# A change to a kernel

A Trainium2 kernel in raw Bass. Each change is traced through the code before it is run; then its result is given, and at the end why.

## The inputs

From the reference program:

~~~python
D_MODEL = 1024
BATCH = 1
SEQ = 512
DEPTH = 1
RET_HEADS = 4
RET_QK_DIM = 128
RET_V_DIM = 256
RET_CHUNK = 128
RET_QK_WIDTH = RET_HEADS * RET_QK_DIM
RET_V_WIDTH = RET_HEADS * RET_V_DIM
ROPE_BASE = 10000.0
SGU_GROUPS = 4
SGU_GROUP_DIM = 256
SGU_CHUNK = 128
SGU_WIDTH = SGU_GROUPS * SGU_GROUP_DIM
IN_WIDTHS = (RET_QK_WIDTH, RET_QK_WIDTH, RET_V_WIDTH, RET_V_WIDTH, SGU_WIDTH, SGU_WIDTH, D_MODEL, D_MODEL)
IN_WIDTH = 7168
IN_SPLITS = (512, 1024, 2048, 3072, 4096, 5120, 6144)
PEER_HEADS = 8
PEER_N_KEYS = 128
PEER_N_EXPERTS = PEER_N_KEYS * PEER_N_KEYS
PEER_KEY_DIM = 256
PEER_HALF = PEER_KEY_DIM // 2
PEER_TOPK = 16
PEER_TOKEN_BLOCK = 128
N_MOD = 6
EPS = 1e-6
_first_inputs = first_inputs
_narrow_inputs = first_inputs
CHUNK = 64
GDN_HEADS = 4
GDN_DK = 128
GDN_DV = 128
CONV_W = 4
GLA_HEADS = 4
GLA_DK = 64
GLA_DV = 128
GLA_RANK = 16
GLA_NORMALIZER = 16.0
HGRN_HEADS = 4
HGRN_EXPAND = 128
HGRN_DV = 128
LB_FLOOR = 1e-30
N_EXPERTS = 16
N_GROUPS = 4
def setup_inputs(seed=0):
    out = dict(first_inputs(seed))
    for name, value in second_inputs(seed + 1).items():
        if name != "x":
            out[name + "_2"] = value
    for name, value in third_inputs(seed + 2).items():
        if name != "x":
            out[name + "_3"] = value
    return out
def setup_inputs(seed=0):
    import zlib
    import numpy as np
    out = dict(_drawn_inputs(seed))
    spreads = {}
    factors = {}
    for name, (base, spread) in spreads.items():
        noise = np.random.default_rng([zlib.crc32(name.encode()), seed]).standard_normal(out[name].shape)
        drawn = base * np.exp(spread * noise) if base else spread * noise
        out[name] = __import__('jax').numpy.asarray(drawn.astype(out[name].dtype))
    for name, factor in factors.items():
        out[name] = (out[name] * factor).astype(out[name].dtype)
    return out
~~~

## The kernel

This version passes the check below. Parts that the changes do not touch are left out, as marked.

~~~python
from collections import namedtuple
from contextlib import ExitStack, contextmanager
from itertools import count
import numpy as np
import concourse.bass as bass
from concourse import mybir
# ... lines 7 to 12 stand in the diff
P = 128
SEQ = 512
NT = SEQ // P
D = 1024
KD = D // P
BANK = 512
QUARTERS = 4
PLACES = {}
NUMBERS = count()
RETIRED = []
PIECE = KD // 2 * BANK
SLOTS = 4
ALPHA = 2.0 ** 0.25
class Core:
    pass
@contextmanager
def stage(nc, name, *signals):
    sems = [nc.alloc_semaphore(f"{name}_{s}") for s in signals]
    clear_retired(nc)
    with nc.Block(no_gpsimd_drain=True) as block:
        yield (block, *sems)
    RETIRED.extend(sems)
# ... lines 35 to 39 left out
def buffers(nc, **shapes):
    with ExitStack() as ctx:
        made = []
        for name, shape in shapes.items():
            shape, dtype = (shape, F32) if isinstance(shape, list) else shape
            made.append(place(nc, ctx, f"{name}_{next(NUMBERS)}", shape, dtype))
        yield made
def place(nc, ctx, name, shape, dtype):
# ... lines 48 to 54 left out
    half = cut.shape[1] // 2
# ... lines 56 to 58 left out
        c, half = divmod(core.loaded, 2)
# ... lines 60 to 69 left out
    first = core.taken
# ... lines 71 to 74 left out
    start, core.splits = core.splits, min(end, 2 * len(core.plan))
# ... lines 76 to 80 left out
def split_piece(nc, core, dve, c, half, cols=PIECE):
# ... lines 82 to 100 left out
def low_piece(nc, core, dve, c, half, cast, number):
    cols = core.plan[c][1][half].shape[1] * core.plan[c][1][half].shape[2]
    dve.wait_ge(cast, number)
    nc.vector.tensor_tensor(core.low[:, half, 0:cols], core.raw[:, half, 0:cols], core.high[:, half, 0:cols].bitcast(F32), ALU.subtract).then_inc(core.split[half], 1)
# ... lines 105 to 125 left out
    for _ in range(number):
        next(steps, None)
def project(nc, core, name, xT, runs, kt=KD, loads=(), beside=None, aside=None, after=None, deferred=False):
# ... lines 129 to 132 left out
    bank = lambda odd, t: core.ps[:, 4 * odd + t, :]
# ... lines 134 to 136 left out
    with stage(nc, name, "free0", "free1", "convolved", "loaded", "first_run", "var_ready", "root_ready", *aside_signals, *after_signals) as (
# ... lines 138 to 186 left out
        def _(dve):
# ... lines 188 to 195 left out
            steps = aside_dve(dve, *aside_sems) if aside is not None and aside_pe is None else iter(())
            if aside_pe is not None:
                steps = aside_dve(lambda t: bank(1 - base % 2, t))(dve, *aside_sems)
# ... lines 199 to 242 left out
        def _(act):
            convs = 0
            steps = aside_act(act, *aside_sems) if aside_act is not None else iter(())
# ... lines 246 to 287 left out
class Pace:
    def __init__(self, part, eng, sems):
        self.steps, self.done = part(eng, *sems) if part is not None else iter(()), 0
    def until(self, number):
        advance(self.steps, number - self.done)
        self.done = max(self.done, number)
    def rest(self):
        for _ in self.steps:
            pass
def turning(nc, core, y, yT, pair):
    bank = lambda n: core.ps[:, pair[n // 2 % 2] + n % 2, :]
    view = lambda n: bank(n).rearrange("p (f t) -> p f t", f=4)
    mine = lambda t: (2 * t, 2 * t + 1)
# ... lines 301 to 312 left out
    def rest(dve, t, copied, cleared):
        for n in mine(t):
            at = transposed_bank(KD, n)
            dve.wait_ge(copied, n + 1)
            nc.vector.tensor_tensor(yT[1][at], view(n), yT[0][at].bitcast(F32), ALU.subtract).then_inc(cleared, 1)
    return turn, copy, rest
PAIRED = [(0, 0), (1, 0), (0, 1), (1, 1), (2, 0), (3, 0), (2, 1), (3, 1)]
def project_along(nc, core, name, xT, runs, banks, side, kt=KD):
# ... lines 321 to 324 left out
    bank = lambda n: core.ps[:, banks[n % len(banks)], :]
    stashing = any(run[3][0] == "stash" for run in runs)
    with stage(nc, name, "freed", *[f"stashed{n}" for n in range(NT if stashing else 0)], "evacuated", "loaded", *side.signals) as (block, freed, *sems):
# ... lines 328 to 404 left out
        done = nc.vector.scalar_tensor_tensor(out[:, back:], u[:, 0:SEQ - back], tap(width - 1 - back), out[:, back:], ALU.mult, ALU.add)
# ... lines 406 to 415 left out
    for half in range(groups):
        bank = (groups * t + half) % 8
# ... lines 418 to 422 left out
    t, half = divmod(n, nf // 4)
# ... lines 424 to 426 left out
def copy_transposed(nc, core, act, nf, dst, transposed, copied=None):
    for n in range(NT * nf // 4):
        act.wait_ge(transposed, n + 1)
        done = nc.scalar.copy(dst[transposed_bank(nf, n)], transposed_view(core, n))
        if copied is not None:
            done.then_inc(copied, 1)
def rest_of_transposed(nc, core, dve, nf, parts, copied):
    for n in range(NT * nf // 4):
        at = transposed_bank(nf, n)
        dve.wait_ge(copied, n + 1)
        nc.vector.tensor_tensor(parts[1][at], transposed_view(core, n), parts[0][at].bitcast(F32), ALU.subtract)
def transpose(nc, core, name, src, dst, nf=KD):
# ... lines 439 to 449 left out
def row_stats(nc, core, dve, src, mv, width, groups, first=0):
# ... lines 451 to 464 left out
def inverse_root(nc, core, pool, v, eps, ready, done, number=0):
# ... lines 466 to 469 left out
def norm(nc, core, name, src, dst, dstT, eps, rms, gain, shift, rows=()):
# ... lines 471 to 528 left out
def closing(nc, core, name, src, yT, how, x, h, eps, rms, gain, shift, loads=(), rows=()):
    first = take(core, name, 2)
    start = plan_splits(core, 2 * core.taken + 1)
    bank = lambda t, j: core.ps[:, 4 * j + t, :]
# ... lines 533 to 535 left out
    part = lambda t, j: x[:, t, j * BANK:(j + 1) * BANK]
    mv = core.mv[:, 0:NT, :]
    with stage(nc, name, "loaded", "rows_loaded", "turned", "raised", "lowered", "summed", "var_ready", "root_ready", "cast", "normed", "transposed", "copied") as (
# ... lines 539 to 621 left out
        def _(dve):
            def lower_turned(t):
                for half in range(2):
                    at = transposed_bank(KD, 2 * t + half)
# ... lines 626 to 655 left out
            def lower_normed(t):
                for half in range(2):
                    at = transposed_bank(KD, 2 * t + half)
# ... lines 659 to 699 left out
SGU_GROUPS, SGU_DIM = 4, 256
# ... lines 701 to 708 left out
    rows = mod[:, 0:2, :].rearrange("p a f -> p (a f)")
# ... lines 710 to 809 left out
        for n, (part, k) in enumerate(lines):
# ... lines 811 to 814 left out
        for n, (part, k) in enumerate(lines):
# ... lines 816 to 824 left out
    H = RET_HEADS
    ra, rb, weights = core.row_b[:, 0:512], core.row_b[:, 512:1024], core.tmp
    decay = rot[:, :, 0:SEQ]
    rows = mod[:, 2:6, :].rearrange("p a f -> p (a f)")
    turned_bank = lambda n: core.ps[:, 4 + n % 2, :]
    loads = [(cosine[:], d["const_cos"]), (sine[:], d["const_sin"])]
    scores = lambda s: (core.ps[:, 0, :], core.ps[:, 1, 0:3 * P], core.ps[:, 2, 0:2 * P], core.ps[:, 1, 3 * P:4 * P])[s]
# ... lines 832 to 857 left out
        def apply(h):
            pe.wait_ge(weighted, NT * (h + 1))
            if h:
                pe.wait_ge(copied, h)
            for t in range(NT):
                for s in range(t + 1):
                    mm = nc.tensor.matmul(out(t), weights[:, s, (t - s) * P:(t - s + 1) * P], v[:, s, h * RET_DV:(h + 1) * RET_DV],
                                          start=s == 0, stop=s == t)
            mm.then_inc(summed, 1)
# ... lines 867 to 958 left out
    turn, copy, rest = turning(nc, core, y, yT, (4, 6))
    loads = [(core.row_a[:], d["ret_gn_g"][0, :].partition_broadcast(P)), (core.row_b[:], d["norm2_g"][0, :].partition_broadcast(P))]
    part = lambda g: y[:, g // RET_HEADS, (g % RET_HEADS) * RET_DV:(g % RET_HEADS + 1) * RET_DV]
# ... lines 962 to 1003 left out
    turn, copy, rest = turning(nc, core, u, yT, (6, 4))
# ... lines 1005 to 1061 left out
    with buffers(nc, a=[P, NT, D], b=[P, NT, D], c=[P, NT, D]) as (a, b, c):
# ... lines 1063 to 1067 left out
        with buffers(nc, cosine=[P, NT, 64], sine=[P, NT, 64]) as (cosine, sine):
# ... lines 1069 to 1075 left out
        with buffers(nc, mixer=[P, SGU_GROUPS, P], mixer_b=[P, SGU_GROUPS]) as (mixer, mixer_b):
# ... lines 1077 to 1170 left out
    H, K, Q = UNIT_HEADS, TOPK, UNIT_PICKS
    rows = d["peer_uv"]
    gate2, product_tmp = mod[:, 5, :], mod[:, 4, :]
    first = take(core, "peer_q", UNITS)
# ... lines 1175 to 1180 left out
    turn_of = [slot_of[:n].count(slot_of[n]) for n in range(total_picks)]
    last_of = [max([m for m in range(n) if slot_of[m] == slot_of[n]], default=None) for n in range(total_picks)]
    with buffers(nc, qT=[P, PAIRS, SEQ], keysT=[P, PAIRS, PEER_KEYS], scores_even=[P, PAIRS, PEER_KEYS],
                 expert=([P, NT, PICKS], U32), sub_s=[P, UNIT_PAIRS, K], sub_i=([P, UNIT_PAIRS, K], U32), sub_f=[P, UNIT_PAIRS, K],
                 top_i=([P, H, K], U32), digit=([P, Q], U32), digit_f=[P, Q], key_f=[P, 2, Q], steps=[P, K],
                 total=[P, H], gates=[P, 2, PEER_HEADS, K], score=[P, PICKS], weight=[P, PICKS]) as (
            qT, keysT, scores_even, expert, sub_s, sub_i, sub_f, top_i, digit, digit_f, key_f, steps, total, gates, score, weight):
# ... lines 1188 to 1568 left out
    with buffers(nc, mod=[P, 6, D], c_col=[P, KD]) as (mod, c_col):
# ... lines 1570 to 1592 left out
def soft_maximum(nc, name, parts):
    with stage(nc, name, "shifted", "logged") as (block, shifted, logged):
        @block.vector
        def _(dve):
            for x, _, sign, bias, _, _ in parts:
                nc.vector.tensor_scalar(x, x, sign, bias, ALU.mult, ALU.add).then_inc(shifted, 1)
# ... lines 1599 to 1638 left out
def gated_heads(nc, core, y, gate, gain, width, before=None):
    f = y.shape[2]
    heads = f // width
# ... lines 1642 to 1650 left out
        part = lambda g: y[:, g // heads, (g % heads) * width:(g % heads + 1) * width]
# ... lines 1652 to 1675 left out
LEVELS = 7
# ... lines 1677 to 1680 left out
def delta_scan(nc, core, d, qkvT, beta_row, g_row, g_tmp, dt_bias, a_rate, cols, masks, u, vb, o, keys, attn, edge, diag, rhs):
    H, N = GDN_HEADS, 2 * GDN_HEADS
# ... lines 1683 to 1686 left out
    part, prod = (core.tmp[:, q:q + 2, :].rearrange("p q (n t) -> p (q n) t", t=P) for q in (0, 2))
    bank = lambda kind, g: core.ps[:, 2 * kind + g, :].rearrange("p (n t) -> p n t", n=NT)
    of = lambda buf, g: buf[:, NT * g:NT * (g + 1), :]
# ... lines 1690 to 1695 left out
    def pe_part(pe, *sems):
        on = on_signals(*sems)
# ... lines 1698 to 1704 left out
        for f in range(N):
            if f >= 5:
                pe.wait_ge(on.unit_scaled, f - 4)
            nc.tensor.matmul(unit_bank(f), core.ident[0:N, f:f + 1].to_broadcast([N, P]), scale_row[:], start=True, stop=True).then_inc(on.unit_spread, 1)
# ... lines 1709 to 1712 left out
        for n, row in enumerate((beta_row, g_row)):
# ... lines 1714 to 1722 left out
        def spread_row(half, n):
# ... lines 1724 to 1728 left out
            nc.tensor.matmul(core.ps[:, 0, :], core.ident[0:H, h:h + 1].to_broadcast([H, P]), g_row[:], start=True, stop=True).then_inc(on.spread, 1)
        def score(half, n, m):
            h, turn = head(half, n), 4 * half + 2 * n + m
            for s in range(NT):
                if n or m:
                    pe.wait_ge(on.applied, NT * (turn - 1) + s + 1)
                nc.tensor.matmul(core.ps[:, 1 + s, 0:SEQ - s * P], qkvT[:, H + h, s * P:(s + 1) * P],
                                 qkvT[:, (H + h, h)[m], s * P:], start=True, stop=True).then_inc(on.scored, 1)
        for half in range(2):
# ... lines 1738 to 1749 left out
            for level in range(LEVELS):
                turn = 2 * (LEVELS * half + level)
                for g in range(2):
                    pe.wait_ge(on.masked, turn + g + 1)
                    if level:
                        pe.wait_ge(on.updated, turn + g - 1)
                    else:
                        pe.wait_ge(on.applied, 4 * NT * (half + 1))
# ... lines 1758 to 1769 left out
            for t in range(NT):
                if t:
                    pe.wait_ge(on.stored, NT * half + t)
# ... lines 1773 to 1784 left out
            pe.wait_ge(on.stored, NT * (half + 1))
            for n in range(2):
# ... lines 1787 to 1791 left out
                mm.then_inc(on.output, 1)
            yield
    def pool_part(pool, *sems):
        on = on_signals(*sems)
# ... lines 1796 to 1804 left out
    def act_part(act, *sems):
        on = on_signals(*sems)
# ... lines 1807 to 1823 left out
        for half in range(2):
# ... lines 1825 to 1829 left out
            for t in range(NT):
                act.wait_ge(on.solved, NT * half + t + 1)
                nc.scalar.activation(u[:, t, 2 * half * P:(2 * half + 2) * P], core.ps[:, 1, 0:2 * P], ACT.Copy, scale=-1.0).then_inc(on.stored, 1)
                yield
            for n in range(2):
                h = head(half, n)
                act.wait_ge(on.output, 2 * half + n + 1)
                nc.scalar.copy(o[:, :, h * P:(h + 1) * P], core.ps[:, 2 + n, :].rearrange("p (t f) -> p t f", t=NT)).then_inc(on.copied, 1)
            yield
    def dve_part(dve, *sems):
        on = on_signals(*sems)
# ... lines 1841 to 1877 left out
        def make_edge(half, n):
# ... lines 1879 to 1881 left out
            nc.vector.tensor_tensor(edge[:], core.ps[:, 0, :].rearrange("p (s t) -> p s t", s=NT),
                                    core.causal[:].unsqueeze(1).to_broadcast([P, NT, P]), ALU.add).then_inc(on.edged, 1)
        def apply_decay(half, n, m):
# ... lines 1885 to 1887 left out
            for s in range(NT):
                dve.wait_ge(on.scored, NT * (4 * half + 2 * n + m) + s + 1)
                nc.vector.tensor_tensor(strip(dst[:, n, :], s), core.ps[:, 1 + s, 0:SEQ - s * P], strip(attn[:, n, :], s), ALU.mult).then_inc(on.applied, 1)
# ... lines 1891 to 1894 left out
        def mask(level, g):
            nc.vector.tensor_tensor(of(part, g), of(diag, g), masks[:, level, :].unsqueeze(1).to_broadcast([P, NT, P]), ALU.mult).then_inc(on.masked, 1)
        for half in range(2):
# ... lines 1898 to 1965 left out
def delta_branch(nc, core, d, lr, o):
    H = GDN_HEADS
    with buffers(nc, qkvT=[P, 3 * H, SEQ], beta_row=[H, SEQ], g_row=[H, SEQ], g_tmp=[H, SEQ], dt_bias=[H, 1], a_rate=[H, 1],
                 cols=[P, 3, H, NT], masks=[P, LEVELS, P]) as (
            qkvT, beta_row, g_row, g_tmp, dt_bias, a_rate, cols, masks):
        u, vb = core.x[:, :, 0:H * P], core.x[:, :, H * P:2 * H * P]
        with buffers(nc, taps=[P, 4, 3 * H]) as (taps,):
            project(nc, core, "delta_in", core.hT, [
                ("aqkv", 3, "feature", ("conv", taps, None, 4, feature_tiles(qkvT))),
                ("few", 1, [(0, FEW)], ("act", ACT.Copy, [(0, H, beta_row), (FEW_AT, H, g_row), (2 * FEW_AT, 16, lr)]))],
                    loads=[(taps[:], d["gdn_conv_c_2"]), (dt_bias[:], d["gdn_dt_bias_c_2"]), (a_rate[:], d["gdn_a_log_c_2"]),
                           (masks[:], d["const_levels"])], aside=keep_tokens(nc, core, d))
        with buffers(nc, keys=[P, 2, PACKED], attn=[P, 2, PACKED], edge=[P, NT, P], diag=[P, 8, P], rhs=[P, 2, P]) as (
                keys, attn, edge, diag, rhs):
            stash = lambda name: (name, 1, "token" if name in ("ag", "bv", "ci") else "feature", ("stash", [core.stash[name]]))
            project_along(nc, core, "delta", core.hT, [stash("ag"), ("ma", 2, "token", ("act", ACT.Copy, columns(core.h))), stash("bqk"), stash("bv"),
                                                       stash("cf"), stash("cq"), stash("ci")], (6, 7),
                          delta_scan(nc, core, d, qkvT, beta_row, g_row, g_tmp, dt_bias, a_rate, cols, masks, u, vb, o, keys, attn, edge, diag, rhs))
LAST = LEVELS
# ... lines 1985 to 2057 stand in the diff
                        if t - s == 1:
                            done = nc.vector.tensor_copy(bias[:, n:n + 1], last[:, s:t])
                        else:
                            done = nc.vector.tensor_reduce(bias[:, n:n + 1], last[:, s:t], AX.X, ALU.add)
                    dve.drain().then_inc(referred, 1)
# ... lines 2063 to 2089 stand in the diff
                def raise_drop(step):
# ... lines 2091 to 2099 stand in the diff
                    heads, q, k, cum, last = units[u]
# ... lines 2101 to 2108 stand in the diff
                def copy_far(u, n):
                    act.wait_ge(far_scored, H * u + n + 1)
                    if u:
                        act.wait_ge(output, u)
                    nc.scalar.copy(cross[:, n, 0:4, :], core.ps[:, 5, :].rearrange("p (n t) -> p n t", n=4))
                    nc.scalar.copy(cross[:, n, 4:6, :], core.ps[:, 6, 0:2 * P].rearrange("p (n t) -> p n t", n=2)).then_inc(crossed, 1)
                def finish(u):
                    act.wait_ge(output, u + 1)
                    for n, (_, _, col) in enumerate(units[u][0]):
                        done = nc.scalar.copy(o[:, :, col:col + P], core.ps[:, out_bank(u, n), :].rearrange("p (t f) -> p t f", t=NT))
# ... lines 2119 to 2171 stand in the diff
                    for n, (_, _, col) in enumerate(units[u][0]):
                        for m, (s, t) in enumerate(far_pairs):
                            mm = nc.tensor.matmul(core.ps[:, out_bank(u, n), t * P:(t + 1) * P], cross[:, n, m, :], v[:, s, col:col + P],
                                                  start=False, stop=m == FAR - 1)
# ... lines 2176 to 2190 stand in the diff
    def pe_part(pe, spare, gated, shifted, logged):
        for u in range(2):
            nc.tensor.matmul(spare(u), w2[:, u * P:(u + 1) * P], lr[:], start=True, stop=True).then_inc(gated, 1)
    def act_part(act, gated, shifted, logged):
        for u in range(2):
            act.wait_ge(shifted, u + 1)
            nc.scalar.activation(cum[:, u, :], logs[:, u, :], ACT.Abs)
        act.drain()
        nc.scalar.activation(cum[:, 0:2, :], cum[:, 0:2, :], ACT.Exp, scale=-1.0)
        act.drain()
        nc.scalar.activation(cum[:, 0:2, :], cum[:, 0:2, :], ACT.Ln, bias=1.0).then_inc(logged, 1)
        yield
    def dve_part(spare):
        def part(dve, gated, shifted, logged):
            for u in range(2):
                dve.wait_ge(gated, u + 1)
                nc.vector.tensor_scalar(logs[:, u, :], spare(u), b2[:, u:u + 1], -1.0, ALU.add, ALU.mult).then_inc(shifted, 1)
            nc.vector.tensor_scalar(qkT[:, 0:2, :], qkT[:, 0:2, :], 64 ** -0.5, None, ALU.mult)
            yield
            dve.wait_ge(logged, 1)
            nc.vector.scalar_tensor_tensor(logs[:], logs[:], 0.0, cum[:, 0:2, :], ALU.max, ALU.add)
            dve.drain()
            nc.vector.tensor_scalar(logs[:], logs[:], -1.0 / 16.0, None, ALU.mult)
            yield
            dve.drain()
            for u in range(2):
                nc.vector.tensor_tensor_scan(cum[:, u, :], core.tile_row[:], logs[:, u, :], 0.0, ALU.mult, ALU.add)
            dve.drain()
            for u in range(2):
                nc.vector.tensor_copy(last[:, u, :], cum[:, u, :].rearrange("p (t n) -> p t n", t=NT)[:, :, P - 1])
            yield
        return part
    return ("gated", "shifted", "logged"), None, dve_part, act_part, pe_part
def gla_branch(nc, core, o, masks, qkT, v, last):
    cum = core.tmp
    units = [([(0, 64, 2 * u * P), (64, 64, (2 * u + 1) * P)], qkT[:, u, :], qkT[:, 2 + u, :], cum[:, u, :], last[:, u, :]) for u in range(2)]
    channel_decay(nc, core, "gla", units, v, o, masks)
LB, LOG_LB, MINUS_LOG_LB, REST, LOG_REST, EXP, TMP = range(7)
def hgrn_bound(nc, core, k, q, logs, lb, number):
    H = 4
    def act_part(act, differed, raised, bounded, logged, keyed):
        act.wait_ge(differed, 1)
        nc.scalar.activation(lb[:, EXP, :], lb[:, EXP, :], ACT.Exp).then_inc(raised, 1)
# ... lines 2234 to 2238 left out
    def act_keys(act, come, differed, raised, bounded, logged, keyed):
        act.wait_ge(come, 16 * number)
        nc.scalar.activation(k[:], logs[:], ACT.Sigmoid, scale=-1.0).then_inc(keyed, 1)
        yield
        nc.scalar.activation(q[:], q[:], ACT.Silu).then_inc(keyed, 1)
        yield
    def dve_part(dve, differed, raised, bounded, logged, keyed):
        nc.vector.tensor_tensor(lb[:, EXP, :], lb[:, TMP, :], lb[:, TMP, :], ALU.subtract).then_inc(differed, 1)
        yield
        dve.wait_ge(raised, 1)
# ... lines 2249 to 2265 left out
    def dve_keys(dve, differed, raised, bounded, logged, keyed):
        dve.wait_ge(keyed, 1)
        for h in range(H):
            nc.vector.tensor_scalar(k[:, h, :], k[:, h, :], lb[:, REST, h:h + 1], None, ALU.mult)
        dve.wait_ge(keyed, 2)
# ... lines 2271 to 2274 left out
    H = 4
# ... lines 2276 to 2316 left out
def hgrn_branch(nc, core, o, masks, q, k, logs, v, last):
    units = [([(0, P, h * P)], q[:, h, :], k[:, h, :], logs[:, h, :], last[:, h, :]) for h in range(4)]
# ... lines 2319 to 2321 left out
def branch_features(nc, core, o, gate, gain, share, oT, squash_share, tables, loads, ahead, bound=None):
    heads = GDN_HEADS
    mv = core.mv[:, 0:NT * heads, :]
    bank = lambda t: core.ps[:, 4 + t, :]
# ... lines 2326 to 2354 left out
    def pool_part(pool, loaded, squashed, var_ready, root_ready, normed, turned, copied, come, *more):
        inverse_root(nc, core, pool, mv[:, :, 1:2], 1e-6, var_ready, root_ready)
        for dst, src in ahead:
            pool.dma_start(dst, src).then_inc(come, 16)
        if ahead:
            pool.wait_ge(come, 16 * len(ahead))
        yield
    def dve_part(dve, loaded, squashed, var_ready, root_ready, normed, turned, copied, come, *more):
        part = lambda g: o[:, g // heads, (g % heads) * P:(g % heads + 1) * P]
# ... lines 2364 to 2380 left out
        for t in range(NT):
            dve.wait_ge(copied, t + 1)
            at = (slice(None), slice(None), slice(t * P, (t + 1) * P))
# ... lines 2384 to 2389 left out
    with buffers(nc, o=[P, NT, SEQ], gain=[P, P], lr=[16, SEQ]) as (o, gain, lr):
        def close(name, gain_name, gate_name, runs, out_plan, squash_share, ahead=(), bound=None, decay=None):
# ... lines 2392 to 2402 left out
        with buffers(nc, masks=[P, LEVELS, P], qkT=[P, 4, SEQ], v=[P, NT, SEQ], w2=[16, 256], b2=[P, 2], logs=[P, 2, SEQ], last=[P, 2, NT]) as (
                masks, qkT, v, w2, b2, logs, last):
# ... lines 2405 to 2408 left out
        with buffers(nc, masks=[P, LEVELS, P], q=[P, 4, SEQ], logs=[P, 4, SEQ], v=[P, NT, SEQ], k=[P, 4, SEQ], last=[P, 4, NT], lb=[P, 7, 4]) as (
                masks, q, logs, v, k, last, lb):
# ... lines 2411 to 2416 left out
    with buffers(nc, yT=([P, 2, KD, SEQ], F32R)) as (yT,):
        closing(nc, core, "out2", core.x, two_parts(yT), ("axpy", ALPHA), core.h, core.x, 1e-5, False, core.row_a[:], core.row_b[:],
                loads=[(core.h[:], core.kept_h)], rows=[(core.row_a[:], d["ln1_g_2"][0]), (core.row_b[:], d["ln1_b_2"][0])])
EXPERTS, GROUPS, MEMBERS, FF = 16, 4, 4, 256
def choose_experts(nc, core, d, combine, chosen):
    first = take(core, "router", 1)
    start = plan_splits(core, 2 * core.taken)
    n = NT * GROUPS
    with buffers(nc, score_row=[EXPERTS, SEQ], score=[P, NT, EXPERTS], sel=[P, NT, EXPERTS], bias=[P, EXPERTS], pair_sums=[P, n, 6], best=[P, n], beats=[P, n, 4, 4],
                 same=[P, n, 4, 4], rank=[P, n, 4], g_rank=[P, n], total=[P, NT], before=[P, 4, 4]) as (
            score_row, score, sel, bias, pair_sums, best, beats, same, rank, g_rank, total, before):
        with stage(nc, "choose", "loaded", "squashed", "turned") as (block, loaded, squashed, turned):
# ... lines 2429 to 2452 left out
            def ranks(dve, values, out, count, lists):
                mine = values.unsqueeze(3).to_broadcast([P, lists, count, count])
# ... lines 2455 to 2497 left out
def place_experts(nc, core, chosen, combine, rows_of, share_of, pieces_of):
    n = NT * EXPERTS
    with buffers(nc, before=[P, P], resets=[P, NT, EXPERTS], order=[P, NT, EXPERTS], number=[P, EXPERTS], whole=([P, EXPERTS], U32),
                 tiles=[P, EXPERTS], base=[P, EXPERTS], place_f=[P, NT, EXPERTS], mine=[P, NT, EXPERTS], part=[P, NT, EXPERTS],
# ... lines 2502 to 2572 left out
RAW_PIECES, CUT_PIECES, ROW_PLACES = 5, 4, 4
def moe(nc, core, d):
# ... lines 2575 to 2578 left out
    turn = {piece: n for n, piece in enumerate(taken)}
    with buffers(nc, combine=[P, NT, EXPERTS], chosen=[P, NT, EXPERTS], rows_of=([P, NT, 2], U32), share_of=[P, NT, 2],
# ... lines 2581 to 2584 left out
        with buffers(nc, raw=[P, RAW_PIECES, PIECE], last_cut=([P, 2, PIECE], F32R), hidden=[P, 2, FF], silu_g=[P, FF], hidden_high=([P, 2, 2, P], F32R),
# ... lines 2586 to 2592 left out
            stored, back = more[RAW_PIECES + ROW_PLACES:RAW_PIECES + ROW_PLACES + 2], more[RAW_PIECES + ROW_PLACES + 2:]
# ... lines 2594 to 2654 left out
            def _(pe):
# ... lines 2656 to 2705 left out
                def merge(t):
                    for which in range(2):
                        pe.wait_ge(back[2 * t + which], 16)
                    for q in range(2):
                        at = slice(q * BANK, (q + 1) * BANK)
# ... lines 2711 to 2766 left out
            def _(dve):
# ... lines 2768 to 2772 left out
                def rest_of_rows(s):
                    for half in range(2):
                        dve.wait_ge(row_high, 2 * s + half + 1)
                        at = slice(4 * half, 4 * half + 4)
# ... lines 2777 to 2784 left out
                def lower(t):
                    for n in (2 * t, 2 * t + 1):
                        at = transposed_bank(KD, n)
# ... lines 2788 to 2838 left out
    one = lambda name, lo, n=1: [(name, kmajor(w, lo + i * BANK, BANK)) for i in range(n)]
# ... lines 2840 to 2849 left out
S_HEADS, S_HEADDIM, S_GROUPS = 16, 64, 4
# ... lines 2851 to 2857 left out
def causal_heads(nc, core, heads, rows, bias, keys, queries, share, scale, values, outputs, finish, weights, row_bank, tables):
    rounds = heads + 2
    edges = lambda h: core.tmp[:, h % NT, :].rearrange("p (s t) -> p s t", s=NT)
    scores = lambda s: (core.ps[:, 1, :], core.ps[:, 2, 0:3 * P], core.ps[:, 3, 0:2 * P], core.ps[:, 2, 3 * P:4 * P])[s]
    turns = ((0, 1), (2, 2), (1, NT), (3, NT))
    row = lambda h: row_bank[h % len(row_bank)]
# ... lines 2864 to 2919 left out
    heads = D // width
    t, h = divmod(g, heads)
    return nc.vector.bn_stats(core.bn[:, g, :], y[:, t, h * width:(h + 1) * width])
def gated_features(nc, core, y, gate, func, gain, width, yT, before, measured, tables, loads):
    heads = D // width
    mv = core.mv[:, 0:NT * heads, :]
    turn, copy, rest = turning(nc, core, y, yT, (4, 6))
# ... lines 2927 to 2942 left out
    def dve_part(dve, loaded, squashed, var_ready, root_ready, normed, turned, copied, cleared):
        for q in range(2):
# ... lines 2945 to 2949 left out
            mine = range(2 * heads * q, 2 * heads * (q + 1))
# ... lines 2951 to 3046 left out
    H = M_HEADS
    dt_row, cs_row, dt_bias, a_rate, s_cols = rates
    with buffers(nc, qkT=[P, KD, SEQ], v=[P, NT, H, P + 1], i_row=[H, SEQ], f_row=[H, SEQ], sum_row=[H, SEQ],
                 i_bias=[H, 1], f_bias=[H, 1], cols=[P, 2, H, NT], den=[P, 2, 2, 1]) as (
            qkT, v, i_row, f_row, sum_row, i_bias, f_bias, cols, den):
        top_row = f_row
        with buffers(nc, taps=[P, 4, KD], conv_bias=[P, KD]) as (taps, conv_bias):
# ... lines 3054 to 3062 left out
        half = lambda h: slice(h % 2 * M_DQK, (h % 2 + 1) * M_DQK)
# ... lines 3064 to 3134 left out
DOWN_ORDER = (0, 1, 2, 3, 5, 4)
# ... lines 3136 to 3451 left out
~~~

## The check

Each version is built for the chip and then run in the instruction-level simulator with its race detector on. The run must end, and the outputs must be finite and agree with the reference within bounds. A version can fail by a data race, a semaphore race, a deadlock, NaN or inf, wrong values, a read of memory that it has not written, or a refusal by the build. The simulator fills memory that was never written with NaN and refuses most reads of bytes that still belong to an earlier tile.

## Change 1, to the kernel above

~~~diff
--- before.py
+++ after.py
@@ -7,6 +7,7 @@
 F32 = mybir.dt.float32
 U32 = mybir.dt.uint32
 F32R = mybir.dt.float32r
+U32 = mybir.dt.uint32
 ACT = mybir.ActivationFunctionType
 ALU = mybir.AluOpType
 AX = mybir.AxisListType
@@ -1985,73 +1986,87 @@
 STEPS = LEVELS + 1
 def channel_decay(nc, core, name, units, v, o, masks, sums=None):
     H = len(units[0][0])
+    HALF = SEQ // 2
     tiles = lambda a: a.rearrange("p (t n) -> p t n", t=NT)
     pairs_of = lambda a, level: a.rearrange("p (b i) -> p b i", i=2 << level)
     older = lambda a, level: pairs_of(a, level)[:, :, 0:1 << level]
     newer = lambda a, level: pairs_of(a, level)[:, :, 1 << level:2 << level]
-    mask_of = lambda level: core.ident[:] if level == LAST else masks[:, level, :]
+    close_set = lambda a, level: a.rearrange("p (b i) -> p b i", i=1 << level)
     far_pairs = [(s, t) for t in range(NT) for s in range(t)]
     FAR = len(far_pairs)
-    steps = [(u, level) for u in range(len(units)) for level in (LAST, *range(LEVELS))]
-    raises = [sum(each != LAST for _, each in steps[:step + 1]) for step in range(len(steps))]
+    order = lambda u: (LAST, *range(LEVELS)) if H == 1 or u == 0 else (0, 1, 2, LAST, *range(3, LEVELS))
+    steps = [(u, level) for u in range(len(units)) for level in order(u)]
+    step_of = [step for step, (_, level) in enumerate(steps) if level != LAST]
+    turn_of = {step: turn for turn, step in enumerate(step_of)}
+    TURNS = len(step_of)
     drop = over(nc, core.row_a, f"{name}_drop", [P, 3, SEQ])
     plan_splits(core, 2 * core.taken + 1)
-    with buffers(nc, keys=[P, 2, SEQ], queries=[P, 2, H, SEQ], scores=[P, 2, H, SEQ], q_tile=[P, H, SEQ], far=[P, FAR, P],
+    with buffers(nc, keys=[P, 2, SEQ], queries=[P, 2, HALF], scores=[P, 2, H, SEQ], q_tile=[P, SEQ], far=[P, FAR, P],
                  bias=[P, FAR], cross=[P, H, FAR, P]) as (keys, queries, scores, q_tile, far, bias, cross):
-        with stage(nc, name, "zeroed_keys", "zeroed_queries", "zeroed_far", "differed", "raised", "keyed", "scored", "masked", "applied", "referred", "raised_far", "far_ready",
+        with stage(nc, name, "zeroed_keys", "zeroed_scores", "summed", "differed", "raised", "keyed", "scored", "placed", "referred", "raised_far", "far_ready",
                    "far_scored", "crossed", "output", "stored") as (
-                block, zeroed_keys, zeroed_queries, zeroed_far, differed, raised, keyed, scored, masked, applied, referred, raised_far, far_ready,
+                block, zeroed_keys, zeroed_scores, summed, differed, raised, keyed, scored, placed, referred, raised_far, far_ready,
                 far_scored, crossed, output, stored):
             out_bank = lambda u, n: (0, 7)[(u + n) % 2]
-            score_bank = lambda step, n: 1 + step % 2 + 2 * n
+            score_bank = lambda turn: 1 + turn % 2
+            def difference(eng, turn):
+                u, level = steps[step_of[turn]]
+                cum = units[u][3]
+                last_old = pairs_of(cum, level)[:, :, (1 << level) - 1:1 << level]
+                if level == 0:
+                    return eng.tensor_tensor(newer(drop[:, turn % 3, :], 0), newer(cum, 0), last_old, ALU.subtract)
+                return eng.tensor_tensor(pairs_of(drop[:, turn % 3, :], level), pairs_of(cum, level),
+                                         last_old.to_broadcast([P, SEQ >> (level + 1), 2 << level]), ALU.subtract)
             @block.gpsimd
             def _(pool):
-                if H == 2:
-                    nc.gpsimd.memset(queries[:, 0], 0.0).then_inc(zeroed_queries, 1)
+                nc.gpsimd.memset(scores[:, 0], 0.0).then_inc(zeroed_scores, 1)
                 nc.gpsimd.memset(keys[:, 1, :], 0.0).then_inc(zeroed_keys, 1)
-                nc.gpsimd.memset(queries[:, 1], 0.0).then_inc(zeroed_queries, 1)
                 nc.gpsimd.memset(keys[:, 0, :], 0.0).then_inc(zeroed_keys, 1)
-                if H == 2:
-                    nc.gpsimd.memset(q_tile[:], 0.0).then_inc(zeroed_far, 1)
+                pool.wait_ge(differed, 2)
+                for turn in range(2, TURNS):
+                    u, level = steps[step_of[turn]]
+                    if turn >= 3:
+                        pool.wait_ge(keyed, turn - 2)
+                    if sums is not None and u:
+                        pool.wait_ge(summed, u)
+                    difference(nc.gpsimd, turn).then_inc(differed, 1)
+                    if turn == 4:
+                        nc.gpsimd.memset(scores[:, 1], 0.0).then_inc(zeroed_scores, 1)
             @block.vector
             def _(dve):
-                def difference(step):
+                def key_step(step):
                     u, level = steps[step]
-                    cum = units[u][3]
                     if level == LAST:
                         return
-                    last_old = pairs_of(cum, level)[:, :, (1 << level) - 1:1 << level]
-                    nc.vector.tensor_tensor(pairs_of(drop[:, step % 3, :], level), pairs_of(cum, level),
-                                            last_old.to_broadcast([P, SEQ >> (level + 1), 2 << level]), ALU.subtract).then_inc(differed, 1)
-                def key_step(step):
-                    u, level = steps[step]
+                    turn = turn_of[step]
                     heads, q, k, cum, last = units[u]
-                    if step >= 2:
-                        dve.wait_ge(scored, step - 1)
-                    if 1 <= step <= 2:
-                        dve.wait_ge(zeroed_keys, step)
-                    if step == 1 or (step == 0 and H == 2):
-                        dve.wait_ge(zeroed_queries, step + H - 1)
-                    if level == LAST:
-                        for n, (r, rows, _) in enumerate(heads):
-                            done = nc.vector.tensor_copy(queries[r:r + rows, step % 2, n, :], q[r:r + rows])
-                    else:
-                        dve.wait_ge(raised, raises[step])
-                        nc.vector.tensor_tensor(older(keys[:, step % 2, :], level), older(drop[:, step % 3, :], level), older(k, level), ALU.mult)
-                        for n, (r, rows, _) in enumerate(heads):
-                            mine = slice(r, r + rows)
-                            done = nc.vector.tensor_tensor(newer(queries[mine, step % 2, n, :], level), newer(drop[mine, step % 3, :], level),
-                                                           newer(q[mine], level), ALU.mult)
-                    done.then_inc(keyed, 1)
-                def mask_step(step):
+                    if turn >= 2:
+                        dve.wait_ge(scored, step_of[turn - 2] + 1)
+                    if 1 <= turn <= 2:
+                        dve.wait_ge(zeroed_keys, turn)
+                    dve.wait_ge(raised, turn + 1)
+                    if level:
+                        nc.vector.tensor_tensor(older(keys[:, turn % 2, :], level), older(drop[:, turn % 3, :], level), older(k, level), ALU.mult)
+                    nc.vector.tensor_tensor(close_set(queries[:, turn % 2, :], level), newer(drop[:, turn % 3, :], level),
+                                            newer(q, level), ALU.mult).then_inc(keyed, 1)
+                def place_step(step):
                     u, level = steps[step]
                     dve.wait_ge(scored, step + 1)
-                    if step >= 2:
-                        dve.wait_ge(applied, step - 1)
-                    for n in range(H):
-                        done = nc.vector.tensor_tensor(tiles(scores[:, step % 2, n, :]), tiles(core.ps[:, score_bank(step, n), :]),
-                                                       mask_of(level).unsqueeze(1).to_broadcast([P, NT, P]), ALU.mult)
-                    done.then_inc(masked, 1)
+                    if step % STEPS == 0:
+                        dve.wait_ge(zeroed_scores, min(u + 1, 2))
+                        if u >= 2:
+                            dve.wait_ge(output, u - 1)
+                    if level == LAST:
+                        for n in range(H):
+                            done = nc.vector.copy_predicated(tiles(scores[:, u % 2, n, :]), core.ident[:].bitcast(U32).unsqueeze(1).to_broadcast([P, NT, P]),
+                                                             tiles(core.ps[:, out_bank(u, n), :]))
+                    else:
+                        half = 1 << level
+                        into = scores[:, u % 2].rearrange("p n (t b i) -> p (n t) b i", t=NT, i=2 * half)[:, :, :, half:2 * half]
+                        mask = newer(masks[:, level, :], level).bitcast(U32).unsqueeze(1).to_broadcast([P, H * NT, P // (2 * half), half])
+                        come = core.ps[:, score_bank(turn_of[step]), 0:H * HALF].rearrange("p (t b i) -> p t b i", t=H * NT, i=half)
+                        done = nc.vector.copy_predicated(into, mask, come)
+                    done.then_inc(placed, 1)
                 def refer(u):
                     last = units[u][4]
                     for n, (s, t) in enumerate(far_pairs):
@@ -2063,27 +2078,25 @@
                 def far_keys(u):
                     heads, q, k, cum, last = units[u]
                     dve.wait_ge(raised_far, u + 1)
-                    for n, (r, rows, _) in enumerate(heads):
-                        nc.vector.tensor_tensor(q_tile[r:r + rows, n, :], q_tile[r:r + rows, n, :], q[r:r + rows], ALU.mult)
+                    nc.vector.tensor_tensor(q_tile[:], q_tile[:], q, ALU.mult)
                     for n, (s, t) in enumerate(far_pairs):
                         done = nc.vector.tensor_tensor(far[:, n, :], far[:, n, :], k[:, s * P:(s + 1) * P], ALU.mult)
                     done.then_inc(far_ready, 1)
-                difference(0)
-                difference(1)
+                difference(nc.vector, 0).then_inc(differed, 1)
+                difference(nc.vector, 1).then_inc(differed, 1)
                 key_step(0)
                 for step, (u, level) in enumerate(steps):
-                    place = step % STEPS
-                    if step + 2 < len(steps):
-                        difference(step + 2)
+                    spot = step % STEPS
                     if step + 1 < len(steps):
                         key_step(step + 1)
-                    if place == 0:
+                    if spot == 0:
                         refer(u)
-                    if place == 3:
+                    if spot == 3:
                         far_keys(u)
-                    if sums is not None and place == STEPS - 2 and u + 1 < len(units):
+                    if sums is not None and spot == 2 and u + 1 < len(units):
                         sums(dve, u + 1)
-                    mask_step(step)
+                        dve.drain().then_inc(summed, 1)
+                    place_step(step)
                 split_piece(nc, core, dve, core.taken, 0)
             @block.scalar
             def _(act):
@@ -2091,9 +2104,10 @@
                     u, level = steps[step]
                     if level == LAST:
                         return
-                    act.wait_ge(differed, raises[step])
-                    for part, sign in ((older, -1.0), (newer, 1.0)):
-                        both = part(drop[:, step % 3, :], level)
+                    turn = turn_of[step]
+                    act.wait_ge(differed, turn + 1)
+                    for part, sign in ((older, -1.0), (newer, 1.0)) if level else ((newer, 1.0),):
+                        both = part(drop[:, turn % 3, :], level)
                         done = nc.scalar.activation(both, both, ACT.Exp, scale=sign)
                     done.then_inc(raised, 1)
                 def raise_far(u):
@@ -2101,8 +2115,7 @@
                     if u:
                         act.wait_ge(far_scored, H * u)
                     act.wait_ge(referred, u + 1)
-                    for n, (r, rows, _) in enumerate(heads):
-                        nc.scalar.activation(q_tile[r:r + rows, n, :], cum[r:r + rows], ACT.Exp)
+                    nc.scalar.activation(q_tile[:], cum, ACT.Exp)
                     for n, (s, t) in enumerate(far_pairs):
                         done = nc.scalar.activation(far[:, n, :], cum[:, s * P:(s + 1) * P], ACT.Exp, bias=bias[:, n:n + 1], scale=-1.0)
                     done.then_inc(raised_far, 1)
@@ -2119,53 +2132,57 @@
                     done.then_inc(stored, 1)
                 raise_drop(0)
                 raise_drop(1)
-                if H == 2:
-                    act.wait_ge(zeroed_far, 1)
                 for step, (u, level) in enumerate(steps):
-                    place = step % STEPS
+                    spot = step % STEPS
                     if step + 2 < len(steps):
                         raise_drop(step + 2)
-                    if place == 0:
+                    if spot == 0:
                         raise_far(u)
-                    if place == 1 and u:
+                    if spot == 1 and u:
                         finish(u - 1)
-                    if place == 5:
+                    if spot == 5:
                         copy_far(u, 0)
-                    if place == 6 and H == 2:
+                    if spot == 6 and H == 2:
                         copy_far(u, 1)
                 finish(len(units) - 1)
             @block.tensor
             def _(pe):
                 def score(step):
                     u, level = steps[step]
-                    k = units[u][2] if level == LAST else keys[:, step % 2, :]
-                    pe.wait_ge(keyed, step + 1)
-                    if step >= 2:
-                        pe.wait_ge(masked, step - 1)
-                    for n in range(H):
+                    heads, q, k, cum, last = units[u]
+                    if level == LAST:
+                        if u >= 3 - H:
+                            pe.wait_ge(stored, u + H - 2)
                         for t in range(NT):
                             at = slice(t * P, (t + 1) * P)
-                            mm = nc.tensor.matmul(core.ps[:, score_bank(step, n), at], k[:, at], queries[:, step % 2, n, at], start=True, stop=True)
+                            for n, (r, rows, _) in enumerate(heads):
+                                mm = nc.tensor.matmul(core.ps[:, out_bank(u, n), at], k[r:r + rows, at], q[r:r + rows, at], start=True, stop=True)
+                    else:
+                        turn = turn_of[step]
+                        pe.wait_ge(keyed, turn + 1)
+                        if turn >= 2:
+                            pe.wait_ge(placed, step_of[turn - 2] + 1)
+                        near = keys[:, turn % 2, :] if level else k
+                        for t in range(NT):
+                            for n, (r, rows, _) in enumerate(heads):
+                                at = n * HALF + t * P // 2
+                                mm = nc.tensor.matmul(core.ps[:, score_bank(turn), at:at + P // 2], near[r:r + rows, t * P:(t + 1) * P],
+                                                      queries[r:r + rows, turn % 2, t * P // 2:(t + 1) * P // 2], start=True, stop=True)
                     mm.then_inc(scored, 1)
-                def apply(step):
-                    u, level = steps[step]
-                    first = step % STEPS == 0
-                    pe.wait_ge(masked, step + 1)
-                    if first and u >= 3 - H:
-                        pe.wait_ge(stored, u + H - 2)
+                def apply(u):
+                    pe.wait_ge(placed, STEPS * (u + 1))
                     for n, (_, _, col) in enumerate(units[u][0]):
                         for t in range(NT):
                             at = slice(t * P, (t + 1) * P)
-                            mm = nc.tensor.matmul(core.ps[:, out_bank(u, n), at], scores[:, step % 2, n, at], v[:, t, col:col + P],
-                                                  start=first and t == 0, stop=False)
-                    mm.then_inc(applied, 1)
+                            nc.tensor.matmul(core.ps[:, out_bank(u, n), at], scores[:, u % 2, n, at], v[:, t, col:col + P], start=t == 0, stop=False)
                 def score_far(u, n):
+                    r, rows, _ = units[u][0][n]
                     pe.wait_ge(far_ready, u + 1)
                     if H * u + n:
                         pe.wait_ge(crossed, H * u + n)
                     for m, (s, t) in enumerate(far_pairs):
-                        mm = nc.tensor.matmul(core.ps[:, 5 + m // 4, (m % 4) * P:(m % 4 + 1) * P], far[:, m, :],
-                                              q_tile[:, n, t * P:(t + 1) * P], start=True, stop=True)
+                        mm = nc.tensor.matmul(core.ps[:, 5 + m // 4, (m % 4) * P:(m % 4 + 1) * P], far[r:r + rows, m, :],
+                                              q_tile[r:r + rows, t * P:(t + 1) * P], start=True, stop=True)
                     mm.then_inc(far_scored, 1)
                 def apply_far(u):
                     pe.wait_ge(crossed, H * (u + 1))
@@ -2176,15 +2193,15 @@
                     mm.then_inc(output, 1)
                 score(0)
                 for step, (u, level) in enumerate(steps):
-                    place = step % STEPS
+                    spot = step % STEPS
                     if step + 1 < len(steps):
                         score(step + 1)
-                    if place == 4:
+                    if spot == 4:
                         score_far(u, 0)
-                    if place == 5 and H == 2:
+                    if spot == 5 and H == 2:
                         score_far(u, 1)
-                    apply(step)
-                    if place == STEPS - 1:
+                    if spot == STEPS - 1:
+                        apply(u)
                         apply_far(u)
 def gla_decay(nc, core, lr, qkT, w2, b2, logs, last):
     cum = core.tmp
~~~

### Trace

1. Hunks in order.
- Second `U32`: same value as the first.
- Setup of `channel_decay`: `HALF` = 256, `close_set`, a per-unit `order`, and `step_of`, `turn_of`, `TURNS`. `queries` becomes [P,2,256] and `q_tile` [P,512].
- Semaphores: `zeroed_queries`, `zeroed_far`, `masked` and `applied` go; `zeroed_scores`, `summed` and `placed` come.
- Pool: zeroes `scores` and `keys`, and makes the differences from turn 2.
- DVE: packed queries; `copy_predicated` replaces the mask product; `q_tile` is one product; `sums` moves from place 6 to spot 2.
- ACT: level 0 raises only the newer half; one `q_tile` exponential.
- PE: LAST scores go to `out_bank`, the others to banks 1 and 2. Matmuls take `r:r + rows`. `apply` runs once per unit.

2. Numbering. For H=2, unit 0 has steps 0..7 as LAST,0..6, and unit 1 has steps 8..15 as 0,1,2,LAST,3..6. So `step_of` = 1..10,12..15 and TURNS = 14. For H=1, LAST falls on steps 0, 8, 16, 24 and TURNS = 28. Each step still gives one `scored` and one `placed`; each turn gives one `differed`, one `raised` and one `keyed`.

3. Is `differed` safe with two incrementing engines? DVE adds two, and Pool's `wait_ge(differed, 2)` precedes its own additions. Count t+1 therefore always means turns 0..t. That ordering is fixed.

4. Drop slots. Pool's turn 3 rewrites slot 0 after `keyed >= 1`; turn 13 rewrites slot 1 after `keyed >= 11`, which is the keying of turn 10. That keying waited for `raised`, so ACT had finished with the slot too. At level 0 Pool or DVE writes only the newer elements, ACT raises only the newer ones, and DVE skips the older product. The unwritten older elements are not read.

5. Do the sums arrive before Pool reads them? HGRN unit 1 starts at turn 7, where Pool waits `summed >= 1`. DVE drains and increments at step 2. Units 2 and 3 start at turns 14 and 21, with sums at steps 10 and 18. DVE reaches step 2 needing turn 2's difference, which needs no sum. The body of `sums` is left out, so its other writes cannot be judged.

6. Keys and queries. Turn 0 is level 0 and uses raw `k`; the older factor there is exp(0)=1, so this is equal arithmetic. Turn 1 writes slot 1 after `zeroed_keys >= 1`, turn 2 writes slot 0 after 2. Turn t waits for `scored >= step_of[t-2]+1`, so the matmul has finished with the slot. Query shapes at level 0 are [P,256,1], at level 6 [P,4,64], both equal to the newer views. Packed tiles begin at 64t, as PE reads them.

7. Placement geometry. At H=2, level 2: `into` is [P,8,16,4], the mask broadcasts to [P,8,16,4], and `come` reads 512 columns as 8 x 16 x 4. At level 0 it is [P,8,64,1], at level 6 [P,8,1,64]. PE writes head n at n*256 + 64t, matching the (n t) order. There are three free dimensions at most, as the broadcasts in `ranks` also have. The one PSUM input is allowed. The float mask is read as same-width bits, nonzero for a one.

8. What supplies elements that no level selects? The Pool zeroes do: unit 0 waits `zeroed_scores >= 1`, unit 1 waits 2, the latter from Pool turn 4. Units 2 and 3 reuse the same selected places after `output >= 1` and 2, so the earlier reader has finished. Successive predicated copies share a rectangle but select disjoint elements, so no selected value needs an earlier copy's result. The Trainium skill does not say whether this instruction reads its output.

9. PSUM banks between engines. Turn 2 writes bank 1 after turn 0's `placed`; turn 10, step 12, waits `placed >= step_of[8]+1` = 10. LAST in GLA unit 1 waits `stored >= 1`, so ACT has read both out banks. HGRN units 2 and 3 wait 1 and 2. `apply` waits `placed >= 8, 16, ...`, so DVE has finished reading LAST's diagonal before `start=True` overwrites that bank. HGRN step 8 uses bank 7 while unit 0 uses bank 0. Far scores remain in 5 and 6 behind `crossed`.

10. PSUM banks within PE. In GLA, do the two heads meet? One turn issues head 0 from partitions 0..63 at columns 0..63 and then head 1 from 64..127 at columns 256..319, both in bank 1, with no wait between. The PSUM page of the Trainium skill warns that different row tiles may not write one bank × quadrant at once, and reports error 1004 for four or more columns. This is a real chip hazard. LAST has its heads in banks 0 and 7, and the two far heads are separated by `crossed`, so only the turn scores have it. The TensorE page of the Trainium skill also says matmuls start and end in program order, so a checker that orders accesses by engine queue finds nothing unordered here. The printed lines do not settle which model the check uses.

11. Accumulation. Every turn matmul starts and stops by itself, so a cleared bit loses nothing. In `apply`, t=0 starts and later matmuls have start False; each covers its own columns, which overwrite where the bits are clear. `apply_far` then accumulates. No other start touches that bank in between, since `score(8)` precedes `apply(0)` in the queue and uses other banks.

12. Deadlock at GLA's unit boundary. PE loop 7 issues score(8), then waits `placed >= 8`; DVE gives it at loop 7 after score(7). `apply_far(0)` waits `crossed >= 2`, from ACT's spots 5 and 6. ACT loop 8 waits `referred >= 2`, given by DVE at loop 8 before its place. finish(0) follows at ACT loop 9. PE loop 10 then issues LAST on `stored >= 1`. At the end, step 15 needs turn 13, with Pool waiting `keyed >= 11`. Nothing closes a cycle.

13. Far path. ACT writes all 128 rows of `q_tile`, DVE multiplies after `raised_far`, and PE takes matching row ranges from `far` and `q_tile`. The zeroed other head is no longer needed. The next rewrite waits `far_scored >= H*u`. Buffers only shrink.

14. Weighing. Bytes, counts, shapes and arithmetic all close. The riskiest new access is GLA's pair of row tiles in one score bank; only PE's in-order queue stands over it, and a detector that models row tiles would report a bank conflict (B) first. Second is the repeated predicated copy into `scores`, closed by disjoint masks. The forecast is a narrow pass.

Verdict before the run: it passes the check (chance of passing: 62 in 100).

### Result

The version failed with a data race.

~~~text
PsumBankConflict: PSUM bank conflict (core 0): PE WRITE(psum) and the earlier PE WRITE(psum) both use PSUM bank 1, partitions 0-31, and nothing orders them: the earlier instruction is PE instruction #5579 and engine PE is only synchronized with PE instructions through #5570. PSUM collision: two Tensor Engine matmuls from different row tiles (stationary operands at SBUF partitions 0 and 64, tiling mode 64x128) write the same PSUM bank quadrant (partitions 0-127 and 0-127) without ordering. The PE array runs different row tiles of one tiling mode concurrently; on trn2 this is NRT error 1004 (PSUM_COLLISION) at 4 or more fp32 columns per matmul and silently wrong sums at 1-2 columns.
Prior Instruction I-16934 :  PE Matmult wait:S[gla_keyed]>=1 out=[dt.float32@psum_set+512:[[4096, 128], [1, 64]]] in=[dt.float32@queries_68_set:[[512, 64], [1, 64]], dt.float32@qkT_58_set+1024:[[2048, 64], [1, 128]]] start_tensor_calc=True stop_tensor_calc=True tile_size=(64, 128) tile_position=(0, 0) 
Current Instruction I-16935 :  PE Matmult out=[dt.float32@psum_set+768:[[4096, 128], [1, 64]]] in=[dt.float32@queries_68_set+32768:[[512, 64], [1, 64]], dt.float32@qkT_58_set+132096:[[2048, 64], [1, 128]]] start_tensor_calc=True stop_tensor_calc=True tile_size=(64, 128) tile_position=(64, 0) 
~~~

## Trying a fix

Step 10 found it: I-16934 at `psum_set+512` and I-16935 at `psum_set+768` are both bank 1, from row tiles (0, 0) and (64, 0). A repair can give each head its own bank; banks 3 and 4, which the old `score_bank` used, allow this without an added wait.

~~~diff
--- before.py
+++ after.py
@@ -2009,5 +2009,5 @@
                 far_scored, crossed, output, stored):
             out_bank = lambda u, n: (0, 7)[(u + n) % 2]
-            score_bank = lambda turn: 1 + turn % 2
+            score_bank = lambda turn, n: 1 + turn % 2 + 2 * n
             def difference(eng, turn):
                 u, level = steps[step_of[turn]]
@@ -2063,8 +2063,9 @@
                     else:
                         half = 1 << level
-                        into = scores[:, u % 2].rearrange("p n (t b i) -> p (n t) b i", t=NT, i=2 * half)[:, :, :, half:2 * half]
-                        mask = newer(masks[:, level, :], level).bitcast(U32).unsqueeze(1).to_broadcast([P, H * NT, P // (2 * half), half])
-                        come = core.ps[:, score_bank(turn_of[step]), 0:H * HALF].rearrange("p (t b i) -> p t b i", t=H * NT, i=half)
-                        done = nc.vector.copy_predicated(into, mask, come)
+                        mask = newer(masks[:, level, :], level).bitcast(U32).unsqueeze(1).to_broadcast([P, NT, P // (2 * half), half])
+                        for n in range(H):
+                            into = scores[:, u % 2, n, :].rearrange("p (t b i) -> p t b i", t=NT, i=2 * half)[:, :, :, half:2 * half]
+                            come = core.ps[:, score_bank(turn_of[step], n), 0:HALF].rearrange("p (t b i) -> p t b i", t=NT, i=half)
+                            done = nc.vector.copy_predicated(into, mask, come)
                     done.then_inc(placed, 1)
                 def refer(u):
@@ -2166,6 +2167,6 @@
                         for t in range(NT):
                             for n, (r, rows, _) in enumerate(heads):
-                                at = n * HALF + t * P // 2
-                                mm = nc.tensor.matmul(core.ps[:, score_bank(turn), at:at + P // 2], near[r:r + rows, t * P:(t + 1) * P],
+                                at = t * P // 2
+                                mm = nc.tensor.matmul(core.ps[:, score_bank(turn, n), at:at + P // 2], near[r:r + rows, t * P:(t + 1) * P],
                                                       queries[r:r + rows, turn % 2, t * P // 2:(t + 1) * P // 2], start=True, stop=True)
                     mm.then_inc(scored, 1)
~~~

Heads now use banks 1 and 3 on even turns, 2 and 4 on odd ones. A bank is reused by the same row tile, after `placed`, which follows both copies. Out banks 0 and 7 and far banks 5 and 6 stay apart, and their changes of row tile already have waits. Counts and buffer sizes stay. The remaining risk is a hidden fault in `copy_predicated`, in the Pool differences or in the left-out `sums`, which this run stopped too early to reach. Chance of passing: 82 in 100.

The patched version failed with a data race.

~~~text
RaceCondition: Single-core race (core 0)
WRITE(scores_69) without proper synchronization with prior op WRITE(scores_69) which is DVE instruction #3130, but this WRITE is only synchronized with DVE instructions through #3129.
Prior Instruction I-16730 : DVE CopyPredicated wait:S[gla_zeroed_scores]>=1 out=[dt.float32@scores_69_set:[[2048, 128], [1, 512]]] in=[dt.uint32@ident_set:[[128, 128], [0, 4], [1, 128]], dt.float32@psum_set:[[4096, 128], [1, 512]]] 
Current Instruction I-16737 : DVE CopyPredicated wait:S[gla_scored]>=2 out=[dt.float32@scores_69_set+1:[[2048, 128], [2, 256]]] in=[dt.uint32@masks_57_set+1:[[896, 128], [0, 4], [2, 64]], dt.float32@psum_set+512:[[4096, 128], [1, 256]]] 
~~~

### A second try, on top of the first

The bank conflict is gone; the first cause and patch held, and a second fault shows, which steps 8 and 14 had passed over. Prior I-16730 is the LAST copy of GLA head 0 into `scores_69` columns 0..511. Current I-16737 is level 0 of the same head: offset 1, step 2, 256 elements. The masks select disjoint elements, but each output pattern names its whole rectangle, so the two writes overlap. The current write waits only `scored` >= 2, which PE can give without that copy, so DVE is synchronized through #3129 and not #3130. The change set this off by gathering all levels in one `scores` slot. A repair must order each level's copies after the previous placement. `placed` counts exactly those, so `placed >= step` in the `else` branch serves every level; LAST in GLA unit 1, after three levels, needs it too.

~~~diff
--- before.py
+++ after.py
@@ -2053,4 +2053,6 @@
                     u, level = steps[step]
                     dve.wait_ge(scored, step + 1)
+                    if step:
+                        dve.wait_ge(placed, step)
                     if step % STEPS == 0:
                         dve.wait_ge(zeroed_scores, min(u + 1, 2))
~~~

The wait stands ahead of both branches, since LAST follows levels in GLA unit 1. Before step s, DVE has issued exactly s increments of `placed`, each on the last copy of its step, so the wait always ends and covers every earlier copy; later increments come after it. The two heads write disjoint rows of `scores`. Slot reuse keeps its `output` wait. What may remain is an unseen fault in later code, chiefly Pool's differences beside the left-out `sums`. Chance of passing: 83 in 100.

The patched version passed the check.

The run confirms both repairs in the check; the patched version was not run on a chip. The first patch takes the two row tiles to different banks, and the second orders the overlapping writes. Each placement now waits for the one before, and each GLA head has a copy of its own; the wait at unit starts is more than that slot needs. The heads do not write "disjoint rows of `scores`": they write disjoint column ranges on the same partitions.

## Why change 1 failed

The rule comes from the message and the Trainium skill's PSUM page: different row tiles of one tiling mode may not write one bank and quadrant without ordering, and disjoint columns do not help. Before the change the operands had full height and `1 + step % 2 + 2 * n` gave each head its own bank. On a chip, the skill gives error 1004 from four fp32 columns, and these matmuls write 64.

The second rule is the detector's: two DVE writes whose access patterns overlap need a synchronization, whatever the predicate selects, and queue order is not one. Before the change each level wrote `scores[:, step % 2, n, :]` after `applied` had counted the last use of that slot. Whether a chip would lose a value without the second wait is not settled by the runs, since the masks select disjoint elements.

The trace in hindsight. Step 10 found the exact pair, columns and rule. It then set against it "a checker that orders accesses by engine queue finds nothing unordered here" and left open whether the check is such a checker. It is not, and step 14 was wrong to forecast a pass while "only PE's in-order queue stands over it". Program order does not order different row tiles of one tiling mode: the PSUM page leaves that to software, and the printed `for n, (r, rows, _)` loop has no wait between its two matmuls. The place called "a real chip hazard" was already the finding.

Step 8 closed the overlapping predicated copies because they "select disjoint elements", and step 14 repeated it as "closed by disjoint masks". The run of the first try stopped at exactly that place, because the detector goes by the output pattern and not by the mask. The patched version passes with `dve.wait_ge(placed, step)`. Disjoint masks show that no two of these copies select the same element, not that the writes are ordered.

To carry over. When a change slices matmul operands to `r:r + rows` with different start partitions, check that no two such row tiles of one tiling mode write the same PSUM bank and quadrant without a wait or an explicit drain between them; TensorE program order and disjoint columns do not make it safe. When it gathers predicated copies in one buffer, judge their order by the whole output pattern, not by the mask.
